# A change to a kernel

A Trainium2 kernel in raw Bass. Each change is traced through the code before it is run; then its result is given, and at the end why.

## The inputs

From the reference program:

~~~python
D_MODEL = 1024
BATCH = 1
SEQ = 512
DEPTH = 1
D_MIX = D_MODEL
D_A = D_MIX // 2
D_B = D_MIX - D_A
CHUNK = 128
H_A = 4
HD_A = D_A // H_A
H_B = 4
HD_B = D_B // H_B
CONV_W = 31
D_FF = 4 * D_MODEL
IN_COLS = 2 * D_A + 2 * D_B
EPS = 1e-6
HEAD_DIM = 64
DSA_HEADS = 8
DIFF_HEADS = 4
DIFF_DIM = 64
IDX_HEADS = 8
IDX_DIM = 64
TOPK_MAX = 256
D_FF_2 = 4 * D_MODEL
ROPE_THETA = 10000.0
Q_BLOCK = 128
NEG = -1e30
DSA_W = DSA_HEADS * HEAD_DIM
DIFF_W = DIFF_HEADS * 2 * DIFF_DIM
MIX_W = DSA_W + DIFF_W
IN_SIZES = (DSA_W, DSA_W, DSA_W,
            IDX_HEADS * IDX_DIM, IDX_DIM, IDX_HEADS,
            DIFF_W, DIFF_W, DIFF_W)
IN_COLS_2 = int(sum(IN_SIZES))
SPLIT_POINTS = tuple(int(v) for v in np.cumsum(IN_SIZES)[:-1])
f32 = jnp.float32
_drawn_inputs = setup_inputs
def setup_inputs(seed=0):
    out = dict(first_inputs(seed))
    for name, value in second_inputs(seed + 1).items():
        if name != "x":
            out[name + "_2"] = value
    return out
def setup_inputs(seed=0):
    import zlib
    import numpy as np
    out = dict(_drawn_inputs(seed))
    spreads = {}
    factors = {'sgu_ln_g': 9.54,
     'sgu_ln_b': 23.607,
     'conv_ln_b': 3.391,
     'g_post_mix_2': 3.989,
     'g_pre_mlp_2': 12.617,
     'g_post_mlp_2': 45.136,
     'g_diff_sub_2': 12.129,
     'lambda_q1_2': 43.528,
     'lambda_k1_2': 200.0,
     'lambda_q2_2': 2.781,
     'sgu_b': 3.059}
    for name, (base, spread) in spreads.items():
        noise = np.random.default_rng([zlib.crc32(name.encode()), seed]).standard_normal(out[name].shape)
        drawn = base * np.exp(spread * noise) if base else spread * noise
        out[name] = __import__('jax').numpy.asarray(drawn.astype(out[name].dtype))
    for name, factor in factors.items():
        out[name] = (out[name] * factor).astype(out[name].dtype)
    return out
~~~

## The kernel

This version passes the check below. Parts that the changes do not touch are left out, as marked.

~~~python
from contextlib import ExitStack
import math
import numpy as np
import concourse.bass as bass
from concourse import mybir
F32 = mybir.dt.float32
F32R = mybir.dt.float32r
ALU = mybir.AluOpType
ACT = mybir.ActivationFunctionType
P = 128
D = 1024
S = 512
KT = D // P
TB = S // P
# ... lines 15 to 19 left out
POOL_TAPS = 10
HEADS = 8
HD = 64
# ... lines 23 to 30 left out
SLOTS = 4
# ... lines 32 to 49 left out
E_V, E_U, E_OUT1 = 8, 12, 16
E_FF1 = E_OUT1 + 16
E_P2 = E_FF1 + 2 * FH
E_VD = E_P2 + 13
E_VA = E_VD + 4
E_QA = E_VA + 4
# ... lines 56 to 80 stand in the diff
                  ("pre_mlp", 8), ("post_mlp", 8), ("conv_b", 4), ("conv_g", 4), ("conv_lb", 4),
                  ("diff_g", 1), ("conv_w", 4 * TAPS)):
    COLS[_name] = _at
    _at += _n
NCOLS = _at
ROW_LNG, ROW_LNB, ROW_BS, ROW_LAM = 0, S, 2 * S, 3 * S
NROWS = 3 * S + 4 * HD
def build(nc, a):
    ctx = ExitStack()
    with ctx:
# ... lines 91 to 111 left out
        ident = sb("ident", [P, P])
# ... lines 113 to 126 left out
        tmp = [sb(f"tmp{i}", [P, S]) for i in range(4)]
        tmb = [sb(f"tmb{i}", [P, S]) for i in range(4)]
        ss2 = tmp[2]
# ... lines 130 to 133 left out
        soft = sb("soft", [P, 32])
# ... lines 135 to 152 left out
        va = at("va", [P, TB, 512], F32, ul_at)
        vd = at("vd", [P, TB, 512], F32, ul_at + 8192)
# ... lines 155 to 157 left out
        ym = at("ym", [P, KT, S], F32, uh_at + 8192)
        y = at("y", [P, KT, S], F32, behind)
        work = at("work", [P, TB, S], F32, behind)
        ki = at("ki", [P, S], F32, behind + 8192)
        cosr = at("cosr", [P, S], F32, behind + 10240)
        sinr = at("sinr", [P, S], F32, behind + 12288)
# ... lines 164 to 170 stand in the diff
        bank = [ctx.enter_context(nc.psum_tensor(f"bank{i}", [P, S], F32)) for i in range(8)]
        NB = bank[7]
        xg_bank = [bank[4], bank[5]]
        sq_bank = [bank[6], bank[3]]
        conv_acc = [bank[5], bank[6]]
        x1_bank = [bank[i] for i in X1_BANKS]
# ... lines 177 to 185 left out
        sums_done, sd_ready, diag_ready, bc_done, bc_used = (
            sem("sums_done"), sem("sd_ready"), sem("diag_ready"), sem("bc_done"), sem("bc_used"))
        xh_ready, xl_ready, sq_ready, sq_added = sem("xh_ready"), sem("xl_ready"), sem("sq_ready"), sem("sq_added")
        xg_ready, x1_ready, part_done, conv_pool = sem("xg_ready"), sem("x1_ready"), sem("part_done"), sem("conv_pool")
        x1_kept, tap_ready, first_even_done = sem("x1_kept"), sem("tap_ready"), sem("first_even_done")
        evacuated, down_out = sem("evacuated"), sem("down_out")
# ... lines 192 to 205 left out
        tables_scaled, rope_step, rope_ready = sem("tables_scaled"), sem("rope_step"), sem("rope_ready")
# ... lines 207 to 211 left out
        scores_done, shifted, exp_done, probs_ready, turned, pT_ready, pv_done, o_kept = (
            sem("scores_done"), sem("shifted"), sem("exp_done"), sem("probs_ready"), sem("turned"),
            sem("pT_ready"), sem("pv_done"), sem("o_kept"))
# ... lines 215 to 223 left out
        def _(sp):
            stream = a["wstream"]
            for k in range(KT):
                for c in {0: (0,), 2: (1,)}.get(k, ()):
# ... lines 228 to 249 left out
        def _(pool):
            nc.gpsimd.memset(ident[:], 0.0).then_inc(consts_ready, 1)
# ... lines 252 to 254 left out
            nc.gpsimd.affine_select(out=ident[:], in_=ident[:], compare_op=ALU.not_equal, fill=1.0, base=0,
# ... lines 256 to 265 left out
            def high(c):
                nc.gpsimd.tensor_scalar(wh[c][:], raw[c][:], 1.0, 1.0, ALU.mult, ALU.mult).then_inc(high_ready, 1)
# ... lines 268 to 271 left out
            for i in range(2):
                half_chunk = slice(512 * i, 512 * i + 512)
                nc.gpsimd.tensor_scalar(wh[0][:, half_chunk], raw[0][:, half_chunk], 1.0, 1.0, ALU.mult, ALU.mult
# ... lines 275 to 304 left out
            def glu(j):
                pool.wait_ge(sig_ready, j + 1)
                pool.wait_ge(glu_ready, j)
                nc.gpsimd.tensor_tensor(gpad[:, j, PAD:], gpad[:, j, PAD:], tmb[j][:], ALU.mult).then_inc(glu_ready, 1)
# ... lines 309 to 313 left out
            def conv_taps(n):
                for t in range(pool_taps[0], pool_taps[0] + n):
# ... lines 316 to 321 left out
                    nc.gpsimd.tensor_scalar(out[:], src, w, None, ALU.mult).then_inc(conv_pool if t == 0 else tap_ready, 1)
# ... lines 323 to 345 left out
            for n in range(last_round * SLOTS, last_round * SLOTS + SLOTS):
                split_chunk(n)
                if n == C_OUT2 + 3:
                    for h in range(DIFF_HEADS):
                        pool.wait_ge(xh_ready, 3 * KT + h + 1)
                        nc.gpsimd.tensor_tensor(xl[:, 4 + h], kept[h][:], xh[:, 4 + h].bitcast(F32), ALU.subtract
                                                ).then_inc(xl_ready, 1)
# ... lines 353 to 357 left out
            for j in range(POOL_TILES):
                k = KT - POOL_TILES + j
                nc.gpsimd.tensor_tensor(y[:, k], y[:, k], rb[:], ALU.mult).then_inc(pool_result, 1)
# ... lines 361 to 363 left out
        def _(pe):
            mm = nc.tensor.matmul
# ... lines 366 to 369 left out
            def chunk_transposed(s, out, mh, ml, operand=None, tiles0=0, start=True, stop=True, hooks={}):
                for k in range(8):
# ... lines 372 to 374 left out
                    last = three(out, wh[s][:, ks], wl[s][:, ks], mh[:, tiles0 + k], ml[:, tiles0 + k],
# ... lines 376 to 378 left out
                last.then_inc(chunk_done, 1)
            def group_natural(n0, b0, before, between=()):
                for j in range(4):
                    s = (n0 + j) % SLOTS
                    pe.wait_ge(split_ready, n0 + j + 1)
                    for t in range(TB):
# ... lines 385 to 388 left out
                        for kk in range(2):
# ... lines 390 to 393 left out
                            last = mm(out, xl[:, k, ts], wh[s][:, ws], start=False, stop=k == 7)
                        if j == 3 and t < 3:
                            last.then_inc(natural_done, 1)
                    last.then_inc(chunk_done, 1)
                    for stage in between[j:j + 1]:
                        stage()
            def several(n0, banks, operand, between=None, evacuated_before=None, lag=0):
                for turn in range(8 + lag * (len(banks) - 1)):
                    for c, b in enumerate(banks):
# ... lines 403 to 414 left out
                        last = three(bank[b][:], wh[s][:, ks], wl[s][:, ks], xh[:, k], xl[:, k], k == 0, k == 7)
                        if k == 7:
                            last.then_inc(chunk_done, 1)
                    if between is not None:
                        between(turn)
            def norm_sums(i, src, which, ready, count, src2=None, at=0):
# ... lines 421 to 423 left out
                for t in range(TB):
                    last = mm(NB[:, at + t:at + t + 1], src[:, t * P:t * P + P], inv[:, which:which + 1],
                              start=True, stop=True)
                if src2 is not None:
                    for t in range(TB):
                        last = mm(NB[:, 4 + t:5 + t], src2[:, t * P:t * P + P], inv[:, which:which + 1],
                                  start=True, stop=True)
                last.then_inc(sums_done, 1)
            def norm_sums_last(i, count):
# ... lines 433 to 437 left out
                for i in range(2):
                    pe.wait_ge(sq_ready, count - 1 + i)
                    for t in range(TB):
                        last = mm(NB[:, t:t + 1], sq[i][:, t * P:t * P + P], inv[:, 0:1], start=False,
                                  stop=i == 1 and t == TB - 1)
                last.then_inc(sums_done, 1)
            def norm_spread(i):
                pe.wait_ge(diag_ready, i + 1)
                mm(NB[:], ones[:], diag[:].rearrange("p a b -> p (a b)"), start=True, stop=True).then_inc(bc_done, 1)
            def conv_center(h):
# ... lines 448 to 454 left out
                mm(bank[4][:], center[:], conv_o[:, h % 2], start=False, stop=True).then_inc(centered, 1)
            def mix_tokens(h):
# ... lines 457 to 464 left out
                for c in range(TB):
                    last = mm(out[:, c * P:c * P + P], vg[:, c, h * P:h * P + P], sguw[:, h],
                              start=False, stop=c == TB - 1)
                last.then_inc(mixed, 1)
# ... lines 469 to 495 left out
            def out1_first(o):
# ... lines 497 to 503 left out
                for k in range(4):
                    pe.wait_ge(mixa_low, k + 1)
                    ws = slice(k * 256 + o % 2 * P, k * 256 + o % 2 * P + P)
                    last = three(bank[o % 4][:], wh[n % SLOTS][:, ws], wl[n % SLOTS][:, ws], uh[:, k], ul[:, k],
                                 k == 0, k == 3)
                last.then_inc(chunk_done if o % 2 else first_even_done, 1)
            def out1_heads(o, ks):
                for k in ks:
# ... lines 512 to 518 left out
                    last = three(bank[o % 4][:], wh[n % SLOTS][:, ws], wl[n % SLOTS][:, ws],
                                 uh[:, 4 + k], ul[:, 4 + k], k == 0, k == 2)
                    if 3 * o + k in (5, 15, 23):
                        last.then_inc(chunk_done, 1)
                    elif k == 2:
                        last.then_inc(part_done, 1)
            def out1_last(o):
# ... lines 526 to 531 left out
                if o >= 4:
                    pe.wait_ge(xl_ready, KT + o - 3)
                ws = slice(o * P, o * P + P)
                last = three(bank[X1_BANKS[o % 4]][:], wh[n % SLOTS][:, ws], wl[n % SLOTS][:, ws], uh[:, 7], ul[:, 7],
                             True, True)
                last.then_inc(chunk_done if o == 7 else part_done, 1)
# ... lines 538 to 557 left out
            def feed_forward(c0, e0, down0, xl0, ul0, i, squares, together, between=None):
                for h in range(2):
                    up0 = c0 + 2 * FH * h
                    first = 0
                    if h == 0:
                        first = 1
                        several(up0, range(together), (xl_ready, xl0), between, evacuated_before=e0 - 4)
                        norms = {0: lambda: norm_sums(i, ss, 0, sq_added, squares), 5: lambda: norm_spread(i)}
                        for c in range(together, 4):
                            pe.wait_ge(split_ready, up0 + c + 1)
                            pe.wait_ge(evacuated, e0 + c - 3)
                            if c == 3 and i == 5:
                                pe.wait_ge(xl_ready, xl0 + KT)
                            elif c == 3:
# ... lines 572 to 574 left out
                    with pe.Fori(first, FH // 4) as r:
# ... lines 576 to 601 left out
            def logits(i0):
                for i in range(i0, i0 + 4):
                    tb, h = 1 + i // HEADS, i % HEADS
                    N = (tb + 1) * P
# ... lines 606 to 614 left out
                    r = slice(64 * (h % 2), 64 * (h % 2) + 64)
                    mm(bank[4 + i % 4][:, 0:N], qi[r, h // 2, tb * P:tb * P + P], ki[r, 0:N],
                       start=True, stop=True).then_inc(logit_done, 1)
            project(C_IDXK, 0, operand=(xl_ready, 2 * KT))
# ... lines 619 to 626 left out
            for t in range(TB):
                last = nc.tensor.transpose(bank[6][:, t * 32:t * 32 + 32], tmp[3][64:96, t * P:t * P + P],
                                           ident[64:96, 64:96])
            last.then_inc(wi_transposed, 1)
# ... lines 631 to 638 left out
            def scores(n):
                diff, h, tb = tile_of(n)
                N = (tb + 1) * P
                if n == 0:
                    for half_moved in rope_moved:
                        pe.wait_ge(half_moved, 16 * 8 * 3)
                    pe.wait_ge(relu_out, 24)
                if n == DIFF_TILES:
# ... lines 647 to 690 stand in the diff
                ws = slice(k % 4 * 256 + o % 2 * P, k % 4 * 256 + o % 2 * P + P)
                return three(out[:], wh[slot][:, ws], wl[slot][:, ws], xh[:, k], xl[:, k], k % 4 == 0, k % 4 == 3)
            def out2_piece(piece):
                o, k = divmod(piece, 4)
                n = C_OUT2 + o // 2
                if k == 0:
                    if o % 2 == 0:
                        pe.wait_ge(split_ready, n + 1)
                    if o == 1:
                        pe.wait_ge(bc_used, 12)
                    if o >= 2:
                        pe.wait_ge(evacuated, E_OUT2 + o - 1)
                last = out2_part(o, 4 + k, n % SLOTS, bank[(2, 7)[o % 2]])
# ... lines 704 to 713 stand in the diff
                    turn(n)
                if n >= 1:
                    values(n - 1)
                if n % 4 == 1 and 1 <= n // 4 <= DIFF_HEADS:
                    h = n // 4 - 1
                    norm_sums(8 + h, sq[h % 2], 1, head_sq, 5 + h, at=4 * (h % 2))
                if n in SPREAD_AT:
                    h = SPREAD_AT[n]
# ... lines 722 to 733 left out
            for m in range(n, TILES + 1):
                step(m)
            def out2(m, ks):
                n = C_OUT2 + 4 + m
                pe.wait_ge(split_ready, n + 1)
                if m == 0 and ks[0] == 0:
                    pe.wait_ge(xl_ready, 3 * KT + 4 + 3)
                if m == 1 and ks[0] == 0:
                    pe.wait_ge(evacuated, E_OUT2 + 8)
                for o in (2 * m, 2 * m + 1):
                    if m >= 2:
                        pe.wait_ge(evacuated, E_OUT2 + 8 + o - 3)
                    for k in ks:
                        last = out2_part(o, k, n % SLOTS, bank[OUT2_BANKS[o % 4]])
                    if ks[-1] == 3:
                        last.then_inc(chunk_done if o % 2 else even_out_done, 1)
# ... lines 750 to 762 left out
            mm(bank[6][:], ones[:], diag[:].rearrange("p a b -> p (a b)"), start=True, stop=True).then_inc(last_spread, 1)
        @block.scalar
        def _(act):
# ... lines 766 to 768 left out
            A(soft[:, 0:1], eps[:, 0:1], ACT.Sqrt).then_inc(table_loaded, 1)
# ... lines 770 to 775 left out
            def norm_rb(i, out):
                act.wait_ge(bc_done, i + 1)
                A(out[:], NB[:], ACT.Copy).then_inc(bc_used, 1)
# ... lines 779 to 787 left out
            for k in range(KT):
                act.wait_ge(x_loaded[k], 16)
                A(xh[:, k], x[:, k], ACT.Copy, scale=col("norm1", k)).then_inc(xh_ready, 1)
                if k >= 2:
                    act.wait_ge(xl_ready, k - 1)
                A(xg_bank[k % 2][:], x[:, k], ACT.Copy, scale=col("norm1", k)).then_inc(xg_ready, 1)
# ... lines 794 to 802 left out
            def sigmoid(j):
                act.wait_ge(evacuated, 2 * j + 2)
                A(tmb[j][:], tmp[j][:], ACT.Sigmoid).then_inc(sig_ready, 1)
            def head_in(h):
# ... lines 807 to 811 left out
                A(cm[:, h % 2], bank[4][:], ACT.Copy).then_inc(cm_ready, 1)
            def head_out(h):
# ... lines 814 to 818 left out
                out = bank[4] if h == 3 else tmb[2 + h % 2]
                A(out[:], tmp[2 + h % 2][:], ACT.Silu, scale=col("conv_g", h), bias=col("conv_lb", h)
                  ).then_inc(silu_ready, 1)
                act.wait_ge(silu_ready, h + 1)
                A(uh[:, 4 + h], out[:], ACT.Copy).then_inc(mixb_high, 1)
            def u_gelu(j):
                act.wait_ge(evacuated, E_U + j + 1)
                A(ug[:, j], tmp[j % 2][:], ACT.Gelu).then_inc(u_ready, 1)
# ... lines 827 to 832 left out
            def a_high(h):
                act.wait_ge(mix_used, h + 1)
                A(uh[:, h], bank[h][:], ACT.Copy).then_inc(mixa_high, 1)
# ... lines 836 to 856 left out
            A(soft[:, 0:1], eps[:, 0:1], ACT.Sqrt).then_inc(table_loaded, 1)
# ... lines 858 to 860 left out
            A(soft[:, 0:1], eps[:, 0:1], ACT.Sqrt).then_inc(table_loaded, 1)
# ... lines 862 to 864 left out
            A(soft[:, 0:1], eps[:, 0:1], ACT.Sqrt).then_inc(table_loaded, 1)
            for k in range(KT):
                act.wait_ge(x1_ready, k + 1)
                A(xh[:, k], x1_bank[k % 4][:], ACT.Copy, scale=col("norm2", k)).then_inc(xh_ready, 1)
                A(x[:, k], x1_bank[k % 4][:], ACT.Copy).then_inc(x1_kept, 1)
# ... lines 870 to 875 left out
            def hidden(e0, u0):
                for h in range(2):
                    with act.Fori(0, FH // 4) as r:
                        for c in range(4):
# ... lines 880 to 882 left out
                            A(tmb[c][:], tmp[c][:], ACT.Square).then_inc(square_ready, 1)
                            A(uh[:, bass.ds(r * 4 + c, 1), :].rearrange("p a n -> p (a n)"), tmp[c][:], ACT.Square
# ... lines 885 to 887 left out
            for k in range(KT):
                act.wait_ge(down_out, 8 + k + 1)
                A(xh[:, k], x[:, k], ACT.Copy, scale=fgp[:, k:k + 1]).then_inc(xh_ready, 1)
# ... lines 891 to 899 left out
            def move_rope(g, dst, m):
                act.wait_ge(rope_ready, g + 1)
# ... lines 902 to 907 left out
            for p0 in (0, 64):
                act.dma_start(ki[p0:p0 + 32, :], tmb[0][0:32, :]).then_inc(ki_moved, 16)
                act.dma_start(ki[p0 + 32:p0 + 64, :], tmb[1][0:32, :]).then_inc(ki_moved, 16)
            act.wait_ge(wi_transposed, 1)
            A(wnat[:].rearrange("p a b -> p (a b)"), bank[6][:, 0:P], ACT.Copy).then_inc(wnat_ready, 1)
            move_rope(0, qi, 0)
            move_rope(1, qi, 1)
            def relu(i0):
                for i in range(i0, i0 + 4):
                    N = (2 + i // HEADS) * P
# ... lines 918 to 922 left out
                    A(relus[i % 4][:, 0:N], bank[4 + i % 4][:, 0:N], ACT.Relu).then_inc(relu_out, 1)
            def natural(dst, n0, before):
                for t in range(TB):
# ... lines 926 to 929 left out
                    A(dst[:, t], bank[(1 + t) % 4][:], ACT.Copy, scale=rn1[:, t:t + 1]).then_inc(evacuated, 1)
# ... lines 931 to 936 left out
            relu(16)
            move_rope(4, kd, 0)
            relu(20)
            move_rope(5, kd, 1)
            natural(vd, C_VD, 3)
            natural(va, C_VA, 6)
# ... lines 943 to 962 stand in the diff
                    act.wait_ge(ki_moved, 64)
                    act.wait_ge(rope_ready, 6)
                if h >= 2:
                    act.wait_ge(sums_done, 6 + h)
                A(kept[h][:], bank[1 if h == 3 else 6][:], ACT.Copy).then_inc(o_kept, 1)
                act.wait_ge(o_kept, h + 1)
                A(sq[h % 2][:], kept[h][:], ACT.Square).then_inc(head_sq, 1)
            def step(n):
                if 0 <= n < TILES:
                    keep_turned(n)
                if n + 2 < TILES:
                    exp(n + 2)
                for piece in pieces_at(n):
                    o, k = divmod(piece, 4)
                    if k == 3:
# ... lines 978 to 981 left out
                        A(ym[:, o], bank[(2, 7)[o % 2]][:], ACT.Copy).then_inc(evacuated, 1)
                if n % 4 == 0 and 1 <= n // 4 <= DIFF_HEADS:
                    keep_output(n // 4 - 1)
                if n in (9, 17):
                    act.wait_ge(sums_done, n // 8 * 2 + 7)
                    A(sd[:, 0:8], NB[:, 0:8], ACT.Sqrt, bias=eps[:, 0:1]).then_inc(sd_ready, 1)
                if n in HIGH_AT:
                    h = HIGH_AT[n]
# ... lines 990 to 998 stand in the diff
            n = 0
            for c, steps in enumerate(STEPS_AFTER):
                for _ in range(steps):
                    step(n)
                    n += 1
# ... lines 1004 to 1010 left out
            for m in range(n, TILES + 1):
                step(m)
            for k in range(KT):
                act.wait_ge(evacuated, E_OUT2 + 8 + k + 1)
# ... lines 1015 to 1019 left out
                A(ym[:, k], ym[:, k], ACT.Copy, scale=col("post_mix", k)).then_inc(ym_gained, 1)
            for k in range(KT):
                act.wait_ge(x4_ready, k + 1)
                A(xh[:, k], x4_bank[k % 3][:], ACT.Copy, scale=col("pre_mlp", k)).then_inc(xh_ready, 1)
                A(x[:, k], x4_bank[k % 3][:], ACT.Copy).then_inc(x4_kept, 1)
# ... lines 1025 to 1029 left out
            for k in range(KT):
                act.wait_ge(down_out, 24 + k + 1)
                square(y[:, k])
                if k < KT - 1:
                    A(y[:, k], y[:, k], ACT.Copy, scale=col("post_mlp", k)).then_inc(y_gained, 1)
            norm_sd_last(14)
            A(y[:, KT - 1], y[:, KT - 1], ACT.Copy, scale=col("post_mlp", KT - 1)).then_inc(y_gained, 1)
            act.wait_ge(last_spread, 1)
            A(rb[:], bank[6][:], ACT.Copy).then_inc(bc_used, 1)
        @block.vector
        def _(dve):
            V = nc.vector
            chain = [0]
            def link(ins):
                chain[0] += 1
                ins.then_inc(dve_chain, 1)
                dve.wait_ge(dve_chain, chain[0])
            def mul(out, p, q):
                return V.tensor_tensor(out, p, q, ALU.mult)
            squares = [0]
            lows = [0]
            def add_square(acc, first):
                i = squares[0]
                dve.wait_ge(sq_ready, i + 1)
                if first:
# ... lines 1055 to 1059 left out
            def low_part(k, src, gain):
                dve.wait_ge(xh_ready, lows[0] + 1)
                V.scalar_tensor_tensor(out=xl[:, k], in0=src, scalar=gain, in1=xh[:, k].bitcast(F32),
                                       op0=ALU.mult, op1=ALU.subtract).then_inc(xl_ready, 1)
                lows[0] += 1
            def low_of(k, src):
                dve.wait_ge(xh_ready, lows[0] + 1)
                V.tensor_tensor(xl[:, k], src, xh[:, k].bitcast(F32), ALU.subtract).then_inc(xl_ready, 1)
                lows[0] += 1
            def spread(i, r):
                if i:
                    dve.wait_ge(bc_done, i)
                V.tensor_tensor(diag[:], ident[:].unsqueeze(1).to_broadcast([P, TB, P]),
                                r.unsqueeze(2).to_broadcast([P, TB, P]), ALU.mult).then_inc(diag_ready, 1)
            def norm_diag(i, keep=None, last_squares=False):
# ... lines 1075 to 1077 left out
                if last_squares:
                    squares[0] += 2
                    V.reciprocal(rn[:, 0:TB], sd[:, 0:TB]).then_inc(sq_added, 2)
                    dve.wait_ge(sq_added, squares[0])
                else:
                    link(V.reciprocal(rn[:, 0:TB], sd[:, 0:TB]))
                if keep is not None:
                    link(V.tensor_copy(keep[:], rn[:, 0:TB]))
# ... lines 1086 to 1088 left out
            for k in range(KT):
                dve.wait_ge(xh_ready, k + 1)
                dve.wait_ge(xg_ready, k + 1)
                V.tensor_tensor(xl[:, k], xg_bank[k % 2][:], xh[:, k].bitcast(F32), ALU.subtract).then_inc(xl_ready, 1)
# ... lines 1093 to 1106 left out
            def gate(j):
                dve.wait_ge(chunk_done, C_GLU + 2 * j + 2)
                mul(tmp[j][:], bank[(2 * j + 1) % 4][:], rb[:]).then_inc(evacuated, 1)
            def glu(j):
                dve.wait_ge(sig_ready, j + 1)
                mul(gpad[:, j, PAD:], gpad[:, j, PAD:], tmb[j][:]).then_inc(glu_ready, 1)
            steps = [0]
            DVE_TAPS = [(j, t) for j in range(4) for t in range(POOL_TAPS if j == 3 else 0, TAPS)]
            def conv(taps):
                for i in range(steps[0], steps[0] + taps):
                    j, t = DVE_TAPS[i]
                    first = t - (POOL_TAPS if j == 3 else 0)
# ... lines 1119 to 1131 left out
                    else:
                        out = (conv_o if t % 2 else conv_a)[:, j % 2] if t >= TAPS - 2 else acc
                        ins = V.scalar_tensor_tensor(out=out, in0=src, scalar=w, in1=acc, op0=ALU.mult, op1=ALU.add)
                    ins.then_inc(conv_step, 1)
                steps[0] += taps
            def u_scale(j):
# ... lines 1138 to 1143 left out
                mul(tmp[j % 2][:], bank[j % 4][:], rb[:]).then_inc(evacuated, 1)
            def head_scale(h):
# ... lines 1146 to 1148 left out
                mul(tmp[2 + h % 2][:], cm[:, h % 2], NB[:]).then_inc(bc_used, 1)
# ... lines 1150 to 1158 left out
            def v_factors():
# ... lines 1160 to 1162 left out
                V.tensor_scalar(mvs[:, :, 4:5], mvs[:, :, 5:6], -1.0, None, ALU.mult).then_inc(v_factor, 1)
# ... lines 1164 to 1296 left out
            def hidden(h, e0, u0, up0):
                with dve.Fori(0, FH // 4) as r:
                    for c in range(4):
# ... lines 1300 to 1302 left out
                        V.scalar_tensor_tensor(out=tmp[c][:], in0=bank[c][:], scalar=0.0, in1=rb[:], op0=ALU.max,
                                               op1=ALU.mult).then_inc(evacuated, 1)
# ... lines 1305 to 1337 left out
            link(mul(tmp[0][:, 0:HD], rows[:, ROW_LAM:ROW_LAM + HD], rows[:, ROW_LAM + HD:ROW_LAM + 2 * HD]))
            V.reduce_sum(nlam[:, 0:1], tmp[0][:, 0:HD], mybir.AxisListType.X).then_inc(lam_dots, 1)
            link(mul(tmp[1][:, 0:HD], rows[:, ROW_LAM + 2 * HD:ROW_LAM + 3 * HD], rows[:, ROW_LAM + 3 * HD:]))
            V.reduce_sum(nlam[:, 1:2], tmp[1][:, 0:HD], mybir.AxisListType.X).then_inc(lam_dots, 1)
            dve.wait_ge(sd_ready, 7)
            dve.wait_ge(diag_ready, 6)
            link(V.reciprocal(rn[:, 0:4], sd[:, 0:4]))
            link(mul(stats[:, 0, 0:4], rn[:, 0:4], NB[:, 4:8]))
            mul(rn[:, 4:8], stats[:, 0, 0:4], rn[:, 0:4]).then_inc(second_mean, 1)
            dve.wait_ge(sd_ready, 8)
            link(V.reciprocal(stats[:, 1, 0:4], sd[:, 4:8]))
            link(mul(rn1[:], stats[:, 1, 0:4], rn[:, 0:4]))
# ... lines 1350 to 1359 left out
            link(mul(tmp[0][0:32, :], b0[0:32, :], cosr[0:32, :]))
            link(mul(tmp[1][0:32, :], b0[32:64, :], sinr[0:32, :]))
            link(V.tensor_tensor(tmb[0][0:32, :], tmp[0][0:32, :], tmp[1][0:32, :], ALU.subtract))
            link(mul(tmp[0][0:32, :], b0[32:64, :], cosr[0:32, :]))
            link(mul(tmp[1][0:32, :], b0[0:32, :], sinr[0:32, :]))
            V.tensor_tensor(tmb[1][0:32, :], tmp[0][0:32, :], tmp[1][0:32, :], ALU.add).then_inc(ki_ready, 1)
            V.scalar_tensor_tensor(out=tmp[3][64:96, :], in0=b0[64:96, :], scalar=IDX_SCALE, in1=rb[64:96, :],
                                   op0=ALU.mult, op1=ALU.mult).then_inc(evacuated, 1)
            def rope_first(g, n, first):
                dve.wait_ge(chunk_done, n + 1)
                if g:
                    dve.wait_ge(rope_ready, g)
                else:
                    dve.wait_ge(ki_ready, 1)
                mul(tmp[0][:], first[:], cosr[:]).then_inc(rope_step, 1)
                mul(tmb[3][:], first[:], sinr[:]).then_inc(evacuated, 1)
            def rope_second(g, n, second):
                dve.wait_ge(chunk_done, n + 2)
                mul(tmp[1][:], second[:], sinr[:]).then_inc(rope_step, 1)
                mul(tmp[2][:], second[:], cosr[:]).then_inc(evacuated, 1)
            def rope_join(g, out0):
# ... lines 1381 to 1383 left out
                V.tensor_tensor(ropey[:, g % 2, 0], tmp[0][:], tmp[1][:], ALU.subtract).then_inc(rope_step, 1)
                dve.wait_ge(evacuated, out0 + 2)
                dve.wait_ge(rope_step, 3 * g + 3)
                V.tensor_tensor(ropey[:, g % 2, 1], tmp[2][:], tmb[3][:], ALU.add).then_inc(rope_ready, 1)
# ... lines 1388 to 1391 left out
            def index_scores(i0):
                for i in range(i0, i0 + 4):
                    tb, h = 1 + i // HEADS, i % HEADS
                    N = (tb + 1) * P
                    dve.wait_ge(relu_out, i + 1)
                    w = wnat[:, tb, h:h + 1]
                    if h == 0:
                        dve.wait_ge(wnat_ready, 1)
                        ins = V.tensor_scalar(work[:, tb, 0:N], relus[i % 4][:, 0:N], w, None, ALU.mult)
                    else:
                        dve.wait_ge(score_step, i)
                        ins = V.scalar_tensor_tensor(out=work[:, tb, 0:N], in0=relus[i % 4][:, 0:N], scalar=w,
                                                     in1=work[:, tb, 0:N], op0=ALU.mult, op1=ALU.add)
                    ins.then_inc(score_step, 1)
                    if h == HEADS - 1:
                        dve.wait_ge(score_step, i + 1)
                        link(V.tensor_tensor(work[:, tb, N - P:N], work[:, tb, N - P:N], mask[:, S - P:], ALU.add))
            marks = [0]
            def top(rounds):
                for _ in range(rounds):
                    for q in range(3):
                        N = (q + 2) * P
                        if marks[0]:
                            dve.wait_ge(top_step, marks[0] + q - 2)
                        V.max(max8[:, q], work[:, q + 1, 0:N]).then_inc(top_step, 1)
                    for q in range(3):
                        N = (q + 2) * P
                        dve.wait_ge(top_step, marks[0] + q + 1)
                        V.match_replace(work[:, q + 1, 0:N], max8[:, q], work[:, q + 1, 0:N], TAKEN
                                        ).then_inc(top_step, 1)
                    marks[0] += 6
            def x3_scale(k0):
                if k0 == 0:
                    dve.wait_ge(bc_used, 8)
                for k in (k0, k0 + 1):
                    V.scalar_tensor_tensor(out=x[:, k], in0=x[:, k], scalar=col("final", k), in1=rb2[:],
                                           op0=ALU.mult, op1=ALU.mult).then_inc(x3_ready, 1)
# ... lines 1429 to 1446 left out
            dve.wait_ge(lam_exp, 1)
            link(V.tensor_tensor(nlam[:, 4:5], nlam[:, 3:4], nlam[:, 2:3], ALU.subtract))
            link(V.tensor_scalar(nlam[:, 5:6], nlam[:, 4:5], -LAM_INIT, None, ALU.add))
            dve.wait_ge(x3_ready, KT)
            def shift(n):
                diff, h, tb = tile_of(n)
# ... lines 1453 to 1464 stand in the diff
                diff, h, tb = tile_of(n)
                N = (tb + 1) * P
                slot = 2 * (n % 3)
# ... lines 1468 to 1476 stand in the diff
                    link(V.tensor_scalar(p, p, soft[:, f:f + 1], None, ALU.mult))
# ... lines 1478 to 1486 stand in the diff
                if n + 2 < TILES:
                    shift(n + 2)
                if n in (10, 18):
                    b = n // 8 - 1
                    dve.wait_ge(sd_ready, 9 + b)
                    link(V.reciprocal(rn[:, 0:8], sd[:, 0:8]))
                    spread(8 + 2 * b, rn[:, 0:4])
                if n in SPREAD_AT:
                    h = SPREAD_AT[n]
                    dve.wait_ge(bc_done, 9 + h)
                    V.scalar_tensor_tensor(out=kept[h][:], in0=kept[h][:], scalar=diff_gain[:], in1=NB[:],
# ... lines 1498 to 1505 stand in the diff
                    low_of(pair, bank[(6, 1)[pair % 2]][:])
            step(-2)
            step(-1)
            n = 0
            for c, steps in enumerate(STEPS_AFTER):
                for _ in range(steps):
# ... lines 1512 to 1523 left out
                if c == 6:
                    dve.wait_ge(top_step, marks[0])
                    for tb in range(1, TB):
                        N = (tb + 1) * P
                        V.tensor_scalar(work[:, tb, 0:N], work[:, tb, 0:N], TAKEN / 2, NEG, ALU.is_gt, ALU.mult
                                        ).then_inc(top_step, 1)
                    dve.wait_ge(top_step, marks[0] + 3)
            for m in range(n, TILES + 1):
                step(m)
            low_of(3, bank[1][:])
            dve.wait_ge(evacuated, E_OUT2 + 8)
# ... lines 1535 to 1543 left out
            def x4_scale(k):
                if k == 0:
                    dve.wait_ge(bc_done, 13)
                else:
                    dve.wait_ge(xl_ready, 4 * KT + max(k - 2, 0))
# ... lines 1549 to 1662 left out
~~~

## The check

Each version is built for the chip and then run in the instruction-level simulator with its race detector on. The run must end, and the outputs must be finite and agree with the reference within bounds. A version can fail by a data race, a semaphore race, a deadlock, NaN or inf, wrong values, a read of memory that it has not written, or a refusal by the build. The simulator fills memory that was never written with NaN and refuses most reads of bytes that still belong to an earlier tile.

## Change 1, to the kernel above

~~~diff
--- before.py
+++ after.py
@@ -56,25 +56,27 @@
 E_OUT2 = E_QA + 8
 E_FF2 = E_OUT2 + 16
 DIFF_TILES = DIFF_HEADS * TB
-TILES = DIFF_TILES + HEADS * TB
-FILL_FROM = 21
-SPREAD_AT = {11: 0, 12: 1, 19: 2, 21: 3}
-HIGH_AT = {18: 0, 19: 1, 20: 2, 22: 3}
+PAIRS = HEADS // 2
+TILES = DIFF_TILES + PAIRS * TB
+SPREAD_AT = {11: 0, 12: 1, 19: 2, 20: 3}
+HIGH_AT = {16: 0, 17: 1, 20: 2, 21: 3}
+PIECES = {20: 2, 21: 1, 24: 2, 27: 2, 30: 2, 32: 2}
 OUT2_BANKS = (0, 6, 2, 3)
 X1_BANKS = (4, 5, 6, 3)
 STEPS_AFTER = (2, 1, 1, 1, 1, 1, 1, 1)
 def pieces_at(n):
-    if n < FILL_FROM:
+    if n < min(PIECES):
         return range(0)
-    doubled = (26, 30, 34, 38)
-    first = n - FILL_FROM + sum(d < n for d in doubled)
-    return range(first, first + 1 + (n in doubled))
+    first = sum(PIECES.get(m, 3) for m in range(min(PIECES), n))
+    return range(first, first + PIECES.get(n, 3))
 def tile_of(n):
     if n < DIFF_TILES:
         return True, n // TB, n % TB
     return False, (n - DIFF_TILES) // TB, n % TB
-def score_tile(n):
-    return 2 * n if n < DIFF_TILES else DIFF_TILES + n
+def turns_to(n):
+    return n + 1 if n < DIFF_TILES else DIFF_TILES + 2 * (n - DIFF_TILES + 1)
+def turns_of(n):
+    return range(1 if n < DIFF_TILES else 2)
 COLS = {}
 _at = 0
 for _name, _n in (("norm1", 8), ("norm2", 8), ("final", 8), ("pre_mix", 8), ("post_mix", 8),
@@ -164,7 +166,8 @@
         probs5 = at("probs5", [P, S], F32, behind + 8192)
         probs6 = at("probs6", [P, S], F32, behind + 14336)
         probs = [probs4[:, i] for i in range(4)] + [probs5[:], probs6[:]]
-        pT = [tmp[3], tmb[2]]
+        pT = [[tmp[3], tmp[0]], [tmb[2], tmp[1]]]
+        turn_bank = [3, 0]
         relus = [sq[0], sq[1], tmb[2], tmp[3]]
         kept = [tmb[0], tmb[1], rb, ss]
         assert behind + 16384 <= nc.sbuf_usable_end, (behind + 16384, nc.sbuf_usable_end)
@@ -647,44 +650,50 @@
                     for half_moved in rope_moved:
                         pe.wait_ge(half_moved, 16 * 8 * 5)
                 q, k = (qd, kd) if diff else (qa, ka)
-                for g in ((2 * h, 2 * h + 1) if diff else (h,)):
-                    i = score_tile(n) + (g % 2 if diff else 0)
-                    if i >= 2:
-                        pe.wait_ge(shifted, i - 1)
-                    r = slice(64 * (g % 2), 64 * (g % 2) + 64)
-                    mm(bank[4 + i % 2][:, 0:N], q[r, g // 2, tb * P:tb * P + P], k[r, g // 2, 0:N],
+                for e in range(2):
+                    if n:
+                        pe.wait_ge(shifted, 2 * n + e - 1)
+                    r = slice(64 * e, 64 * e + 64)
+                    mm(bank[4 + e][:, 0:N], q[r, h, tb * P:tb * P + P], k[r, h, 0:N],
                        start=True, stop=True).then_inc(scores_done, 1)
             def turn(n):
                 diff, h, tb = tile_of(n)
-                pe.wait_ge(probs_ready, n + 1)
-                if n == DIFF_TILES:
-                    pe.wait_ge(evacuated, E_OUT2)
-                elif n:
-                    pe.wait_ge(pT_ready, n if diff else n - 1)
-                out = bank[3 if diff or n % 2 else 0]
-                for j in range(tb + 1):
-                    last = nc.tensor.transpose(out[:, j * P:j * P + P], probs[2 * (n % 3)][:, j * P:j * P + P], ident[:])
-                last.then_inc(turned, 1)
+                for e in turns_of(n):
+                    pe.wait_ge(probs_ready, turns_to(n - 1) + e + 1)
+                    if n == DIFF_TILES and e == 1:
+                        pe.wait_ge(evacuated, E_OUT2)
+                    elif n:
+                        pe.wait_ge(pT_ready, turns_to(n - 2) + e + 1)
+                    out = bank[turn_bank[e]]
+                    for j in range(tb + 1):
+                        last = nc.tensor.transpose(out[:, j * P:j * P + P], probs[2 * (n % 3) + e][:, j * P:j * P + P],
+                                                   ident[:])
+                    last.then_inc(turned, 1)
             def values(n):
                 diff, h, tb = tile_of(n)
+                t = slice(tb * P, tb * P + P)
                 if diff:
-                    out, v, cs = bank[1 if h == 3 else 6][:], vd, slice(h * P, h * P + P)
+                    out = bank[1 if h == 3 else 6][:, t]
                     if tb == 0 and h == 3:
                         pe.wait_ge(evacuated, E_OUT2)
                     elif tb == 0 and h:
                         pe.wait_ge(o_kept, h)
                 else:
-                    pair = h // 2
-                    out = bank[(6, 1)[pair % 2]][64 * (h % 2):64 * (h % 2) + 64]
-                    v, cs = va, slice(h * HD, h * HD + HD)
-                    if tb == 0 and h in (0, 2):
-                        pe.wait_ge(o_kept, 3 if h == 0 else 4)
-                    elif tb == 0 and h % 2 == 0 and h:
-                        pe.wait_ge(xl_ready, 3 * KT + 4 + pair - 1)
-                pe.wait_ge(pT_ready, n + 1)
+                    out = bank[(6, 1)[h % 2]][:, t]
+                    if tb == 0 and h < 2:
+                        pe.wait_ge(o_kept, 3 + h)
+                    elif tb == 0:
+                        pe.wait_ge(xl_ready, 3 * KT + 4 + h - 1)
+                pe.wait_ge(pT_ready, turns_to(n))
                 for j in range(tb + 1):
-                    last = mm(out[:, tb * P:tb * P + P], v[:, j, cs], pT[n % 2][:, j * P:j * P + P],
-                              start=j == 0, stop=j == tb)
+                    b = slice(j * P, j * P + P)
+                    if diff:
+                        last = mm(out, vd[:, j, h * P:h * P + P], pT[n % 2][0][:, b], start=j == 0, stop=j == tb)
+                        continue
+                    for e in range(2):
+                        c = (2 * h + e) * HD
+                        last = mm(out[64 * e:64 * e + 64], va[:, j, c:c + HD], pT[n % 2][e][:, b],
+                                  start=j == 0, stop=j == tb)
                 last.then_inc(pv_done, 1)
             def out2_part(o, k, slot, out):
                 pe.wait_ge(xl_ready, 3 * KT + (k + 4) % 8 + 1)
@@ -704,10 +713,8 @@
                 if k == 3:
                     last.then_inc(chunk_done if o % 2 else even_out_done, 1)
             def step(n):
-                if n + 2 <= DIFF_TILES:
+                if n + 2 < TILES:
                     scores(n + 2)
-                if DIFF_TILES < n + 3 < TILES:
-                    scores(n + 3)
                 for piece in pieces_at(n):
                     out2_piece(piece)
                 if 0 <= n < TILES:
@@ -943,20 +950,23 @@
             def exp(n):
                 diff, h, tb = tile_of(n)
                 N = (tb + 1) * P
-                for e in range(2 if diff else 1):
+                for e in range(2):
                     slot = 2 * (n % 3) + e
-                    act.wait_ge(shifted, score_tile(n) + e + 1)
+                    act.wait_ge(shifted, 2 * n + e + 1)
                     A(probs[slot][:, 0:N], probs[slot][:, 0:N], ACT.Exp, scale=-1.0, bias=soft[:, slot:slot + 1],
                       accum_out=soft[:, 8 + slot:9 + slot]).then_inc(exp_done, 1)
             def keep_turned(n):
                 diff, h, tb = tile_of(n)
                 N = (tb + 1) * P
-                act.wait_ge(turned, n + 1)
                 if n >= 2:
                     act.wait_ge(pv_done, n - 1)
                 else:
                     act.wait_ge(score_step, 24)
-                A(pT[n % 2][:, 0:N], bank[3 if diff or n % 2 else 0][:, 0:N], ACT.Copy).then_inc(pT_ready, 1)
+                if n == DIFF_TILES:
+                    act.wait_ge(rope_ready, 10)
+                for e in turns_of(n):
+                    act.wait_ge(turned, turns_to(n - 1) + e + 1)
+                    A(pT[n % 2][e][:, 0:N], bank[turn_bank[e]][:, 0:N], ACT.Copy).then_inc(pT_ready, 1)
             def keep_output(h):
                 act.wait_ge(pv_done, 4 * (h + 1))
                 if h == 0:
@@ -990,9 +1000,9 @@
                     act.wait_ge(chunk_done, C_OUT2)
                     act.wait_ge(bc_used, 9 + h)
                     A(xh[:, 4 + h], kept[h][:], ACT.Copy).then_inc(xh_ready, 1)
-                if n > DIFF_TILES and n % 8 == 0:
-                    pair = (n - DIFF_TILES) // 8 - 1
-                    act.wait_ge(pv_done, n)
+                if n > DIFF_TILES + TB and n % TB == 1 or n == TILES:
+                    pair = (n - DIFF_TILES - 1) // TB - (n != TILES)
+                    act.wait_ge(pv_done, DIFF_TILES + TB * (pair + 1))
                     A(xh[:, pair], bank[(6, 1)[pair % 2]][:], ACT.Copy).then_inc(xh_ready, 1)
             step(-2)
             step(-1)
@@ -1453,12 +1463,11 @@
                 N = (tb + 1) * P
                 m = mask[:, S - N:] if diff or tb == 0 else work[:, tb, 0:N]
                 if n >= 3:
-                    dve.wait_ge(turned, n - 2)
-                for e in range(2 if diff else 1):
-                    i = score_tile(n) + e
+                    dve.wait_ge(turned, turns_to(n - 3))
+                for e in range(2):
                     slot = 2 * (n % 3) + e
-                    dve.wait_ge(scores_done, i + 1)
-                    V.tensor_tensor_reduce(out=probs[slot][:, 0:N], in0=bank[4 + i % 2][:, 0:N], in1=m,
+                    dve.wait_ge(scores_done, 2 * n + e + 1)
+                    V.tensor_tensor_reduce(out=probs[slot][:, 0:N], in0=bank[4 + e][:, 0:N], in1=m,
                                            scale=-ATT_SCALE, scalar=3e38, op0=ALU.add, op1=ALU.min,
                                            accum_out=soft[:, slot:slot + 1]).then_inc(shifted, 1)
             def normalise(n):
@@ -1468,9 +1477,9 @@
                 f = 16 + 4 * (n % 3)
                 p = probs[slot][:, 0:N]
                 if n >= 3:
-                    dve.wait_ge(probs_ready, n - 2)
+                    dve.wait_ge(probs_ready, turns_to(n - 3))
                 if diff:
-                    dve.wait_ge(exp_done, score_tile(n) + 2)
+                    dve.wait_ge(exp_done, 2 * n + 2)
                     link(V.reciprocal(soft[:, f:f + 2], soft[:, 8 + slot:10 + slot]))
                     mul(soft[:, f + 2:f + 3], soft[:, f + 1:f + 2], nlam[:, 5:6]).then_inc(dve_chain, 1)
                     chain[0] += 1
@@ -1478,9 +1487,11 @@
                     V.scalar_tensor_tensor(out=p, in0=probs[slot + 1][:, 0:N], scalar=soft[:, f + 2:f + 3],
                                            in1=p, op0=ALU.mult, op1=ALU.add).then_inc(probs_ready, 1)
                 else:
-                    dve.wait_ge(exp_done, score_tile(n) + 1)
-                    link(V.reciprocal(soft[:, f:f + 1], soft[:, 8 + slot:9 + slot]))
-                    V.tensor_scalar(p, p, soft[:, f:f + 1], None, ALU.mult).then_inc(probs_ready, 1)
+                    for e in range(2):
+                        p = probs[slot + e][:, 0:N]
+                        dve.wait_ge(exp_done, 2 * n + e + 1)
+                        link(V.reciprocal(soft[:, f + e:f + e + 1], soft[:, 8 + slot + e:9 + slot + e]))
+                        V.tensor_scalar(p, p, soft[:, f + e:f + e + 1], None, ALU.mult).then_inc(probs_ready, 1)
             def step(n):
                 if 0 <= n < TILES:
                     normalise(n)
@@ -1498,8 +1509,8 @@
                                            op0=ALU.mult, op1=ALU.mult).then_inc(bc_used, 1)
                     if h % 2 == 0:
                         spread(9 + h, rn[:, 4:8])
-                if n > DIFF_TILES + 8 and n % 8 == 1:
-                    pair = (n - DIFF_TILES) // 8 - 1
+                if n > DIFF_TILES + TB and n % TB == 2:
+                    pair = (n - DIFF_TILES) // TB - 1
                     if pair == 0:
                         dve.wait_ge(xl_ready, 3 * KT + DIFF_HEADS)
                         lows[0] += DIFF_HEADS
~~~

### Trace

1. The diff, hunk by hunk.
 - Constants: `PAIRS` = 4, so `TILES` falls from 48 to 32. `SPREAD_AT`, `HIGH_AT` and `PIECES` are rescheduled, and `turns_to`/`turns_of` are new.
 - Buffers: `pT` becomes two pairs and gains `tmp[0]` and `tmp[1]`; `turn_bank = [3, 0]`.
 - PE: `scores` fills banks 4 and 5 for every tile, `turn` makes one or two transposes, `values` fills both halves of bank 6 or 1, and `step` issues scores two tiles ahead.
 - ACT: `exp`, `keep_turned` and the pair copies into `xh`.
 - DVE: `shift`, `normalise` and the pair `low_of`.

2. Tile arithmetic. `tile_of(16)` gives pair 0, tb 0; `tile_of(31)` gives pair 3, tb 3. `turns_to(-1)` = 0, `turns_to(15)` = 16, `turns_to(16)` = 18, `turns_to(31)` = 48. The turns sum to 16 + 2·16 = 48, so the counts agree.

3. Scores. Tile n, half e writes `bank[4 + e]` and waits `shifted, 2 * n + e - 1`. The previous user of that bank is tile n-1, half e, whose shift is increment 2(n-1)+e+1 = 2n+e-1. At n=1: 1 and 2. At n=16: 31 and 32. At n=31: 61 and 62. At n=0 the kept `relu_out, 24` covers the logits in banks 4 and 5. The halves are different row tiles; the Trainium skill forbids two row tiles in one bank at once, and here the banks differ. Index `q[r, h]` equals the old g//2 = h for g = 2h+e. This closes.

4. Shift and the probs slots. Slots 2(n%3)+e were all used by the diff tiles, so no buffer is new. Tile n overwrites tile n-3, waiting `turned, turns_to(n - 3)`: n=19 waits 18, both transposes of tile 16. Slot 1 of a diff tile is read only by DVE's combining op, and `turned` follows its `probs_ready`. `scores_done, 2 * n + e + 1` matches one increment per half.

5. Normalise. Columns f and f+1 lie in 16..25, within the 32 of `soft`. Is a column rewritten while tile n-3 still reads it? `probs_ready, turns_to(n - 3)` covers both scalings. Each reciprocal goes through `link`, so the following `tensor_scalar` sees it. That matters because the Trainium skill, on the Vector engine, says a DVE read after write needs a semaphore. ACT's accumulator columns 8+slot are rewritten only after a shift issued behind the linked reciprocal.

6. Transposes. n=16: e=0 waits `probs_ready` 17 and `pT_ready` `turns_to(14)+1` = 16, which is tile 15's copy out of bank 3. e=1 waits `evacuated, E_OUT2` for bank 0. n=17: `pT_ready` 17 and 18, exactly tile 16's two copies. n=31: 45 and 46, tile 30's copies. n=1: 1. Banks 3 and 0 are read before each rewrite.

7. `keep_turned`. Is `tmp[0]` or `tmp[1]` still in use by rope? `rope_join` reads both and finishes with `rope_ready`, whose last op waits `rope_step, 3 * g + 3`, the subtract. Tile 16 waits `rope_ready, 10`. Ten groups fit `16 * 8 * 5` for five rope tensors of two groups each, although the later calls are left out. Reuse waits `pv_done, n - 1`, meaning values(n-2). The other printed users of `tmp[0]` and `tmp[1]` are before rope or in the later feed-forward. After the loop DVE passes `low_of(3, ...)`, which follows the pair 3 copy and hence `pv_done` 32.

8. Values. For a pair, each half writes 64 partitions of one bank, interleaved over j: e=0 start, e=1 start, e=0 add, e=1 add. Would one `start` clear the other's bits? The Trainium skill's PSUM page makes the zero region the bank times the quadrants written; partitions 0–63 and 64–127 are separate quadrants. A new tb starts other columns after the old columns are complete, so no unfinished sum is lost. These are column tiles, which may share a bank. Head column `c = (2 * h + e) * HD` lands in order.

9. Reuse of banks 6 and 1. Pair 0 waits `o_kept` 3 (head 2, bank 6), pair 1 waits 4 (head 3, bank 1). Pairs 2 and 3 wait `xl_ready` 3·KT+5 and +6, the low parts of pairs 0 and 1. ACT copies: n=21 → (4)//4-1 = 0, `pv_done` 20; n=25 → 1, 24; n=29 → 2, 28; n=32 → 15//4 = 3, 32. DVE: n=22, 26, 30 → pairs 0, 1, 2, then `low_of(3)`. PE needs pair 0's low at step 25, made at DVE step 22; pair 1's at step 29, made at 26. No cycle there.

10. Order on `xh_ready`. Heads go at ACT steps 16, 17, 20, 21. At step 21 the head branch is ahead of pair 0 in code, so heads hold 3·KT+1..4 and pairs follow. DVE waits `xl_ready` 3·KT+4 before pair 0, keeping Pool's and DVE's increments apart.

11. The spread schedule. Head 3's spread moves from 21 to 20. PE step 20 needs `diag` made at DVE step 19 after head 2, the same adjacency as steps 11 and 12. The body after `h = SPREAD_AT[n]` on PE is left out. ACT needs `bc_used` 11 at step 20 (DVE 19) and 12 at step 21 (DVE 20); DVE 20 needs only PE step 20 and ACT step 18. It can proceed.

12. Pieces. Steps 20..32 take 2,1,3,3,2,3,3,2,3,3,2,3,2 = 32 pieces. Pieces 0 and 1 need heads 0 and 1, ready after ACT 16 and 17; piece 2 at step 21 needs head 2 (ACT 20); piece 3 at 22 needs head 3 (ACT 21). Bank 7 starts with piece 4, step 22, behind `bc_used, 12` from DVE 20.

13. Could an evacuation wait form a cycle? ACT evacuates a piece's bank after `keep_turned` of the same step, and PE's turn follows its pieces, so the evacuated piece must be in an earlier step. Piece 8 (23) against 3 (22); 12 (25) against 7 (23); 16 (26) against 11 (25); 20 (28) against 15 (26); 24 (29) against 19 (28); 28 (31) against 23 (29). All are strictly earlier.

14. After the loop, out2 uses banks 0, 6, 2, 3. values(31) waits `pT_ready` 48, so banks 0 and 3 are read out. Bank 6 is covered by `xl_ready` 3·KT+7, and bank 2 by `evacuated, E_OUT2 + 8`. The remaining tail is left out.

15. Weighing. No printed line yields a fault. The riskiest new access is ACT writing `tmp[0]` and `tmp[1]` as transposed probabilities; `act.wait_ge(rope_ready, 10)` closes it. What remains is a left-out line depending on old counts or on `tmp[0]`. The forecast is a pass.

Verdict before the run: it passes the check (chance of passing: 83 in 100).

### Result

The version passed the check. It also gave the right result on a Trainium2 chip.

## Why change 1 passed

A near version failed with a data race:

~~~text
RaceCondition: Single-core race (core 0)
READ(ss_74) without proper synchronization with prior op WRITE(ss_74) which is DVE instruction #732, but this READ is only synchronized with DVE instructions through #731.
Prior Instruction I-7579 : DVE TensorScalarPtr wait:S[bc_done]>=12 out=[dt.float32@ss_74_set:[[512, 128], [1, 512]]] in=[dt.float32@ss_74_set:[[512, 128], [1, 512]], dt.float32@diff_gain_95_set:[[1, 128], [1, 1]], dt.float32@bank7_set:[[512, 128], [1, 512]]] op0=AluOpType.mult reverse0=False op1=AluOpType.mult reverse1=False apply_transpose=False is_tensor_scalar_addr=False is_scalar_tensor_tensor=True is_tensor_tensor_scan=False negate_second_output=False  update:S[bc_used]++1
[cut]
~~~

From that version to this one:

~~~diff
--- before.py
+++ after.py
@@ -1001,7 +1001,7 @@
                     act.wait_ge(bc_used, 9 + h)
                     A(xh[:, 4 + h], kept[h][:], ACT.Copy).then_inc(xh_ready, 1)
-                if n > DIFF_TILES and n % TB == 0:
-                    pair = (n - DIFF_TILES) // TB - 1
-                    act.wait_ge(pv_done, n)
+                if n > DIFF_TILES + TB and n % TB == 1 or n == TILES:
+                    pair = (n - DIFF_TILES - 1) // TB - (n != TILES)
+                    act.wait_ge(pv_done, DIFF_TILES + TB * (pair + 1))
                     A(xh[:, pair], bank[(6, 1)[pair % 2]][:], ACT.Copy).then_inc(xh_ready, 1)
             step(-2)
@@ -1510,5 +1510,5 @@
                     if h % 2 == 0:
                         spread(9 + h, rn[:, 4:8])
-                if n > DIFF_TILES + TB and n % TB == 1:
+                if n > DIFF_TILES + TB and n % TB == 2:
                     pair = (n - DIFF_TILES) // TB - 1
                     if pair == 0:
~~~

The place most easily broken is the order of increments on ACT's one counter `xh_ready`. Pool takes head h with `pool.wait_ge(xh_ready, 3 * KT + h + 1)` and then reads `kept[h]`, so the first four counts after 24 must be the heads. For head 3 (`kept[3]` is `ss`) Pool waits for 28.

`HIGH_AT` puts the heads at ACT steps 16, 17, 20 and 21. In the near version `n > DIFF_TILES and n % TB == 0` copied pair 0 at step 20, after head 2 and before head 3. The 28th increment was then pair 0's, which waits only for `pv_done`.

The message names the write: `ss_74`, scaled by `diff_gain_95` after `bc_done>=12`, which is head 3. The reader is cut off. It is likely Pool's subtraction, since ACT's own copy of head 3 waits `bc_used, 9 + h` = 12, incremented by that very write.

Here `n % TB == 1` with `n > DIFF_TILES + TB` first copies a pair at step 21, behind the head branch in code. Count 28 is head 3's, and that copy is behind `bc_used` 12. The rule comes from the code: a wait for part of a semaphore's count proves a particular one of its events only if the increments come in an order that puts that event within the part waited for.

The trace in hindsight. The forecast was right. Step 10 decided it: "the head branch is ahead of pair 0 in code, so heads hold 3·KT+1..4". That is the order the near version broke. The step did not quote Pool's wait, which depends on it, and step 15 ranked the `tmp[0]` and `tmp[1]` copies as riskiest instead. On recount, no step that the forecast rests on is false. Two small slips remain: step 1 calls `PIECES` rescheduled although the diff adds it, and step 4 says that only DVE's combining op reads slot 1 of a diff tile, although ACT's `exp` reads it in place before the `exp_done` that the combining op waits for. Steps 7, 11 and 14 leaned on left-out lines: the later rope calls, the PE spread body and the tail. The pass settles those doubts for the simulator, and the reported right result on a Trainium2 chip stands beside it.

To carry over. When a schedule change moves increments on a semaphore shared by several producers' results, recount which event gives each number that another engine waits for, including consumers the diff does not touch.
